# A change to a kernel

A Trainium2 kernel in raw Bass. Each change is traced through the code before it is run; then its result is given, and at the end why.

## The inputs

From the reference program:

~~~python
D_MODEL = 1024
BATCH = 1
SEQ = 512
DEPTH = 2
N_MIXERS = 2
D_FF = 2816
EPS = 1e-6
A_HEADS = 4
A_DK = 128
A_DV = 256
A_QK = A_HEADS * A_DK
A_V = A_HEADS * A_DV
A_CONV = 4
A_CHUNK = 64
A_PROJ = 2 * A_QK + 2 * A_V + 2 * A_HEADS
B_HEADS = 4
B_DH = 128
B_DV = 2 * B_DH
B_QK = B_HEADS * 2 * B_DH
B_V = B_HEADS * B_DV
B_PROJ = 2 * B_QK + B_V
ROPE_THETA = 500000.0
ROPE_DIM = B_DH // 4
Q_BLOCK = 128
N_A = (DEPTH + 1) // 2
N_B = DEPTH // 2
kernel_name = "hybrid_mlstm_diffattn_macaron_adaln"
_drawn_inputs = setup_inputs
def setup_inputs(seed: int = 0) -> dict:
    key = jax.random.key(seed)
    ks = jax.random.split(key, 24)
    f32 = jnp.float32
    def nrm(k, shape, scale):
        return jax.random.normal(k, shape, f32) * scale
    x = nrm(ks[0], (BATCH, SEQ, D_MODEL), 1.0)
    c = nrm(ks[1], (BATCH, D_MODEL), 1.0)
    offs = jax.random.randint(ks[2], (BATCH, 1), 0, 1024, dtype=jnp.int32)
    positions = (offs + jnp.arange(SEQ, dtype=jnp.int32)[None, :]).astype(jnp.int32)
    ada_w = nrm(ks[3], (DEPTH, D_MODEL, 9 * D_MODEL), 0.3 * D_MODEL ** -0.5)
    ada_base = jnp.zeros((DEPTH, 3, 3, D_MODEL), f32).at[:, :, 2, :].set(1.0)
    ada_b = (ada_base + nrm(ks[4], (DEPTH, 3, 3, D_MODEL), 0.02)).reshape(DEPTH, 9 * D_MODEL)
    norm_g = 1.0 + nrm(ks[5], (DEPTH, 3, D_MODEL), 0.02)
    ffn_w13 = nrm(ks[6], (DEPTH, 2, D_MODEL, 2 * D_FF), D_MODEL ** -0.5)
    ffn_w2 = nrm(ks[7], (DEPTH, 2, D_FF, D_MODEL), D_FF ** -0.5)
    a_w_in = nrm(ks[8], (N_A, D_MODEL, A_PROJ), D_MODEL ** -0.5)
    a_conv_w = nrm(ks[9], (N_A, A_CONV, 2 * A_QK), A_CONV ** -0.5)
    a_conv_b = nrm(ks[10], (N_A, 2 * A_QK), 0.02)
    i_bias = nrm(ks[11], (N_A, A_HEADS), 0.1)
    f_bias = jnp.linspace(3.0, 6.0, A_HEADS, dtype=f32)[None, :] + nrm(ks[12], (N_A, A_HEADS), 0.1)
    a_b_if = jnp.concatenate([i_bias, f_bias], axis=-1)
    a_norm_g = 1.0 + nrm(ks[13], (N_A, A_V), 0.02)
    a_w_out = nrm(ks[14], (N_A, A_V, D_MODEL), A_V ** -0.5)
    b_w_in = nrm(ks[15], (N_B, D_MODEL, B_PROJ), D_MODEL ** -0.5)
    b_lam = nrm(ks[16], (N_B, 4, B_DH), 0.1)
    b_norm_g = 1.0 + nrm(ks[17], (N_B, B_DV), 0.02)
    b_w_out = nrm(ks[18], (N_B, B_V, D_MODEL), B_V ** -0.5)
    final_g = 1.0 + nrm(ks[19], (D_MODEL,), 0.02)
    return {"x": x, "c": c, "positions": positions, "ada_w": ada_w, "ada_b": ada_b,
            "norm_g": norm_g, "ffn_w13": ffn_w13, "ffn_w2": ffn_w2,
            "a_w_in": a_w_in, "a_conv_w": a_conv_w, "a_conv_b": a_conv_b, "a_b_if": a_b_if,
            "a_norm_g": a_norm_g, "a_w_out": a_w_out,
            "b_w_in": b_w_in, "b_lam": b_lam, "b_norm_g": b_norm_g, "b_w_out": b_w_out,
            "final_g": final_g}
def setup_inputs(seed=0):
    import zlib
    import numpy as np
    out = dict(_drawn_inputs(seed))
    spreads = {}
    factors = {'a_conv_b': 8.0, 'a_norm_g': 12.773, 'b_norm_g': 23.937, 'final_g': 7.907}
    for name, (base, spread) in spreads.items():
        noise = np.random.default_rng([zlib.crc32(name.encode()), seed]).standard_normal(out[name].shape)
        drawn = base * np.exp(spread * noise) if base else spread * noise
        out[name] = __import__('jax').numpy.asarray(drawn.astype(out[name].dtype))
    for name, factor in factors.items():
        out[name] = (out[name] * factor).astype(out[name].dtype)
    return out
~~~

## The kernel

This version passes the check below. Parts that the changes do not touch are left out, as marked.

~~~python
import math
from contextlib import ExitStack
import numpy as np
import concourse.bass as bass
from concourse import mybir
F32 = mybir.dt.float32
F32R = mybir.dt.float32r
I32 = mybir.dt.int32
ALU = mybir.AluOpType
ACT = mybir.ActivationFunctionType
AX = mybir.AxisListType
P = 128
D = 1024
S = 512
FF = 2816
KT = D // P
FT = FF // P
ST = S // P
HEADS = 4
DK = 128
DV = 256
# ... lines 22 to 30 left out
SLOTS = 4
# ... lines 32 to 34 left out
N13 = 2 * FT
# ... lines 36 to 42 left out
U_F2 = U_F1 + UNITS_FFN
U_B = U_F2 + UNITS_FFN
# ... lines 45 to 56 stand in the diff
N_FFN = (0, 2, 3, 5)
SQUARES = (KT + 1, KT + 4, KT + 1, KT + 1, KT + 4, KT + 1)
SQ_BASE = tuple(sum(SQUARES[:r]) for r in range(SUBS))
# ... lines 60 to 62 left out
Q_A_OUT = 32
Q_B_OUT = 88
# ... lines 65 to 80 left out
        scale = 2.0 ** (10 - math.floor(math.log2(rest)))
# ... lines 82 to 85 left out
def build_trunk(nc, xT, cols, gate_bias, rope_rows, positions, ada, w13, w2, wa, wb, out):
    ctx = ExitStack()
    with ctx:
        def sem(name):
            return ctx.enter_context(nc.semaphore(name))
# ... lines 91 to 93 left out
        def place(name, shape, dt=F32):
            offset = top[0]
            top[0] += (int(np.prod(shape[1:])) * 4 + 31) // 32 * 32
            return at(name, shape, dt, offset)
# ... lines 98 to 103 left out
        buf = [place(f"buf{i}", [P, S]) for i in range(2)]
# ... lines 105 to 119 left out
        ones = place("ones", [P, P])
        ident = place("ident", [P, P])
        mask_st = place("mask_st", [P, P])
        mask_ts = place("mask_ts", [P, P])
        select = place("select", [HEADS, HEADS, P])
# ... lines 125 to 130 stand in the diff
        lam_mul = place("lam_mul", [P, 2])
        lam_exp = place("lam_exp", [P, 2])
# ... lines 133 to 150 left out
        a_qk, a_v, a_o, a_h, neg_m, exp_m = carve(
            [("a_qk", [P, 8, S]), ("a_v", [P, ST, 1024]), ("a_o", [P, 8, S]), ("a_h", [P, 8, S]),
             ("neg_m", [P, HEADS, S]), ("exp_m", [P, HEADS, S])], region, region_end)
        rows = at("rows", [HEADS, 8, S], F32, region + 3 * 16384)
        WT_OFF = (0, 512, 896, 1152)
        a_wt = carve([("a_wt0", [P, 1280]), ("a_wt1", [P, 1280])], ada_region, region)
        b_qk, b_v, b_o, b_at0, b_at1, b_cos, b_sin, b_rot, b_tmp = carve(
            [("b_qk", [P, 16, S]), ("b_v", [P, ST, 1024]), ("b_o", [P, 8, S]),
             ("b_at0", [P, ST, S]), ("b_at1", [P, ST, S]),
             ("b_cos", [ROPE_DIM, S]), ("b_sin", [ROPE_DIM, S]), ("b_rot", [ROPE_DIM, S]),
             ("b_tmp", [ROPE_DIM, S])], region, region_end)
# ... lines 162 to 164 left out
        acc = ctx.enter_context(nc.psum_tensor("acc", [P, 4, S], F32))
        outp = ctx.enter_context(nc.psum_tensor("outp", [P, 2, S], F32))
        stat = ctx.enter_context(nc.psum_tensor("stat", [P, S], F32))
        aux = ctx.enter_context(nc.psum_tensor("aux", [P, S], F32))
# ... lines 169 to 171 left out
        unit_done = sem("unit_done")
        half_done = sem("half_done")
        acc_free = [sem(f"acc_free{i}") for i in range(4)]
        out_free = [sem(f"out_free{i}") for i in range(2)]
# ... lines 176 to 183 left out
        src_ready = sem("src_ready")
# ... lines 185 to 205 left out
        a_qk_ready = sem("a_qk_ready")
        f_arg_ready = sem("f_arg_ready")
        f_log_ready = sem("f_log_ready")
        m_rows_ready = sem("m_rows_ready")
        em_row_ready = sem("em_row_ready")
        u_turned = sem("u_turned")
        u_col_ready = sem("u_col_ready")
        spread_done = sem("spread_done")
        diag_ready = sem("diag_ready")
        decay_ready = sem("decay_ready")
# ... lines 216 to 223 stand in the diff
        s_done = sem("s_done")
# ... lines 225 to 229 left out
        b_sq_ready = sem("b_sq_ready")
        b_ss_done = sem("b_ss_done")
        stored = sem("stored")
# ... lines 233 to 240 stand in the diff
            return aux[:, 0:H2] if half == 0 else stat[:, H2:S]
# ... lines 242 to 351 left out
        def _(pe):
            def three(bank, a_hi, a_lo, b_hi, b_lo, start, stop):
                pe.matmul(bank, a_hi, b_hi, start=start, stop=False)
                pe.matmul(bank, a_hi, b_lo, start=False, stop=False)
# ... lines 356 to 364 stand in the diff
                    last = three(bank, *block_of(base % SLOTS, k), h_hi[:, k, :], h_lo[:, k, :],
                                 k == 0, k == KT - 1)
                last.then_inc(unit_done, 1)
            def first_group(U, T, n):
                for half in range(2):
                    t = tok(half)
                    for pair in range(2):
                        for k in range(KT):
                            if pair == 0:
                                pe.wait_ge(act_lo_ready, Q_IN[n] + 8 * half + k + 1)
# ... lines 375 to 381 stand in the diff
                                    last.then_inc(unit_done, 1)
                            if half == 0 and pair == 1 and k == KT // 2 - 1:
# ... lines 384 to 402 stand in the diff
                        s = u % SLOTS
# ... lines 404 to 410 stand in the diff
                                last = three(acc[:, tt, :], h_hi[:, k, t0:t0 + P], h_lo[:, k, t0:t0 + P],
                                             w_hi[s][:, kk * 512:kk * 512 + 512],
                                             w_lo[s][:, kk * 512:kk * 512 + 512],
                                             k == 0, k == KT - 1)
                        last.then_inc(unit_done, 1)
            def colsum(sums, n):
                for t in range(KT):
                    last = pe.matmul(aux[:, t:t + 1], sums[:, t * P:(t + 1) * P], ones[:, 0:1],
                                     start=True, stop=True)
                last.then_inc(colsum_done, 1)
            def norm_sum(n, half):
# ... lines 422 to 424 left out
                for j in (2 * half, 2 * half + 1):
                    t = slice(j * P, (j + 1) * P)
                    if r >= 0:
                        last = pe.matmul(stat[:, j:j + 1], sumsq[:, t], ones[:, 0:1], start=True, stop=True)
                        continue
                    for k in range(KT):
                        pe.wait_ge(sq_done, k + 1)
                        last = pe.matmul(stat[:, j:j + 1], x_sq[:, k, t], ones[:, 0:1],
# ... lines 433 to 438 left out
            def ffn(p, ada_first, ada_steps):
                U, T, W = U_FFN[p], T_FFN[p], U_FFN[p] + N13
# ... lines 441 to 447 stand in the diff
                            pe.wait_ge(ada_ready, ada_first + i - 1 + more)
# ... lines 449 to 490 left out
                out_tile(KT - 1, 0, tok(1), KT // 2, between=norm_first_half)
# ... lines 492 to 504 stand in the diff
                                         h_hi[:, k, t], h_lo[:, k, t], k == 0, k == KT - 1)
                        last.then_inc(unit_done if half else half_done, 1)
                        if half and s == 4:
                            norm_sum(n, 0)
                        if half and s == 5:
                            spread_rstd(n, 0)
            def mixer_a():
# ... lines 512 to 543 stand in the diff
                    pe.wait_ge(out_free[0], O_A[0] + h + 1)
                    pe.wait_ge(out_free[1], O_A[1] + h + 1)
# ... lines 546 to 552 stand in the diff
                            c0 = h * DV + d * P
# ... lines 554 to 570 stand in the diff
            def mixer_b():
# ... lines 572 to 585 stand in the diff
                def turn(n):
                    h, i = divmod(n, ST)
                    pe.wait_ge(p_ready, n + 1)
                    pe.wait_ge(out_free[n % 2], O_B[n % 2] + n // 2 + 1)
                    for j in range(i + 1):
                        last = pe.transpose(outp[:, n % 2, j * P:(j + 1) * P],
                                            b_p[n % 2][:, 0, j * P:(j + 1) * P], ident[:, :])
                    last.then_inc(turned, 1)
                def mix(h):
                    for j in range(2):
                        pe.wait_ge(out_free[j], O_B[j] + 1 + 2 * h + 2)
                    if h:
                        pe.wait_ge(b_o_ready, h)
                    for d, bank in enumerate((stat, aux)):
                        c0 = h * DV + d * P
                        for j in range(ST):
                            last = pe.matmul(bank[:, j * P:S], b_v[:, j, c0:c0 + P],
                                             b_at[h % 2][:, j, j * P:S], start=j == 0, stop=j == ST - 1)
                    last.then_inc(pv_done, 1)
                pe.wait_ge(rope_done, 16)
                for n in range(4 * HEADS + 2):
                    if n < 4 * HEADS:
                        scores(n)
                    if 1 <= n <= 4 * HEADS:
# ... lines 610 to 617 stand in the diff
            pe.wait_ge(lam_mul_ready, 1)
            pe.matmul(aux[:, 16:18], ones[:, :], lam_mul[:, :], start=True, stop=True).then_inc(lam_sum_done, 1)
# ... lines 620 to 633 left out
        def _(act):
            def high_part(base, more=0, n=1024):
                act.wait_ge(raw_loaded[base % RAWS], 16 * (base // RAWS + 1) + (16 // RAWS) * more)
                if base >= SLOTS:
                    act.wait_ge(unit_done, base + more - SLOTS + 1)
                act.activation(w_hi[base % SLOTS][:, 0:n], raw[base % RAWS][:, 0:n], ACT.Copy)\
                   .then_inc(hi_ready, 1)
# ... lines 641 to 672 left out
            def ffn(p):
                U, T, r = U_FFN[p], T_FFN[p], N_FFN[p]
                def step(i, more):
                    for j in range(2):
                        u, f = U + 4 * i + 2 * j, 2 * i + j
                        F = FT * p + f
                        act.wait_ge(unit_done, u + 1 + 4 * more)
                        if F >= 2:
                            act.wait_ge(g_lo_ready, F - 1 + 2 * more)
# ... lines 682 to 688 stand in the diff
                        high_part(u + 5, 4 * more)
# ... lines 690 to 701 left out
                def last_tile(half):
                    bank = 1 - half
# ... lines 704 to 711 left out
            def out_projection(U, T, r):
# ... lines 713 to 723 stand in the diff
            def mixer_a():
# ... lines 725 to 731 stand in the diff
                act.activation(rows[:, 5, :], rows[:, 3, :], ACT.Exp).then_inc(act_step, 1)
                act.wait_ge(act_step, 1)
                act.activation(rows[:, 6, :], rows[:, 5, :], ACT.Ln, bias=1.0).then_inc(f_log_ready, 1)
# ... lines 735 to 752 stand in the diff
                        u = u_col[:, 4 * j + h:4 * j + h + 1]
                        o = WT_OFF[j]
                        ins = act.activation(a_wt[h % 2][:, o:o + P], buf[h % 2][:, j * P:(j + 1) * P],
                                             ACT.Exp, bias=u)
                        if j < ST - 1:
# ... lines 758 to 771 stand in the diff
                    act.activation(squares[:, 2 * h:2 * h + 2, :], h_src[:, 2 * h:2 * h + 2, :], ACT.Square)\
                       .then_inc(sq_rdy, 1)
                for h in range(HEADS):
                    act.wait_ge(ss_done, h + 1)
                    act.activation(std[:, h, :], acc[:, h, :], ACT.Sqrt, bias=eps[:, 0:1], scale=1.0 / DV)\
                       .then_inc(acc_free[h], 1)
# ... lines 778 to 785 left out
            def mixer_b():
                U, T = U_B, T_B
                for t in range(16):
                    high_part(U + t + 4)
                    act.wait_ge(unit_done, U + t + 1)
                    act.activation(b_qk[:, t, :], acc[:, t % 4, :], ACT.Copy,
                                   scale=DK ** -0.5 if t < 8 else 1.0)\
# ... lines 793 to 798 left out
                def exps(n):
                    h, i = divmod(n, ST)
                    act.wait_ge(max_ready, n + 1)
                    if n >= 2:
# ... lines 803 to 809 stand in the diff
                def keep(n):
                    h, i = divmod(n, ST)
# ... lines 812 to 822 left out
                squares_and_roots(b_o, lambda h: act.wait_ge(b_o_ready, h + 1), b_qk, b_sq_ready, b_ss_done,
# ... lines 824 to 830 stand in the diff
            act.dma_start(rope_row[:, :], rope_rows).then_inc(small_loaded, 16)
# ... lines 832 to 834 left out
            for k in range(KT):
                act.activation(x_sq[:, k, :], x[:, k, :], ACT.Square).then_inc(sq_done, 1)
# ... lines 837 to 851 left out
        def _(dve):
            chain = [0]
            def link(ins):
                chain[0] += 1
                ins.then_inc(dve_step, 1)
                dve.wait_ge(dve_step, chain[0])
            def colv(name, k, n=1):
                return col[:, COLS[name] + k:COLS[name] + k + n]
            def lows(q, bias, make, t=slice(0, S)):
                def low(k):
                    dve.wait_ge(act_hi_ready, q + k + 1)
                    hi = h_hi[:, k, t].bitcast(F32)
                    if bias is None:
                        ins = dve.tensor_tensor(h_lo[:, k, t], buf[k % 2][:, t], hi, ALU.subtract)
# ... lines 866 to 924 left out
            def ada_half(sl, first, more=0):
                for k in range(first, first + 4):
# ... lines 927 to 931 left out
                    else:
                        dve.wait_ge(ada_used, a + 8 * more)
                        ins = dve.scalar_tensor_tensor(out=ada_acc[:, :], in0=ada_raw[k % 2][:, :],
# ... lines 935 to 937 left out
            def ffn(p, ada_first, ada_steps):
                U, T, r = U_FFN[p], T_FFN[p], N_FFN[p]
                def step(i, more, halves, evac):
                    for j in range(2):
# ... lines 942 to 948 stand in the diff
                        if isinstance(more, int):
# ... lines 950 to 960 left out
                done = 1
                if ada_steps > 1:
                    with dve.Fori(0, ada_steps - 1) as i:
                        step(1, i, True, True)
                    done = ada_steps
# ... lines 966 to 990 left out
            def out_projection(U, r):
                prepare_residual(r, 1.0)
                for o in range(4):
                    dve.wait_ge(unit_done, U + o + 1)
                    residual(r, o, o, acc[:, o % 4, :], acc_free[o % 4])
                for o in range(4, KT):
                    dve.wait_ge(half_done, HALVES[r] + o - 4 + 1)
                    residual(r, o, o, acc[:, o % 4, tok(0)], acc_free[o % 4], tok(0))
                def second_half():
                    for o in range(4, KT):
                        dve.wait_ge(unit_done, U + o + 1)
                        residual(r, o + 4, o, acc[:, o % 4, tok(1)], acc_free[o % 4], tok(1))
                return second_half
# ... lines 1004 to 1009 left out
            def mixer_a():
                U, T = U_A, T_A
                for t in range(8):
# ... lines 1013 to 1018 left out
                    for back in range(1, TAPS):
                        ins = dve.scalar_tensor_tensor(out=y[:, back:S], in0=p[:, 0:S - back],
# ... lines 1021 to 1044 left out
                dve.tensor_tensor(R[5], R[1], R[3], ALU.add).then_inc(m_rows_ready, 1)
                v_evac(U + 9, a_v)
# ... lines 1047 to 1053 stand in the diff
                                      neg_m[:, h, :].rearrange("p (j k) -> p j k", k=P),
                                      mask_st[:, :].unsqueeze(1).broadcast_to([P, ST, P]), ALU.add)\
                       .then_inc(diag_ready, 1)
                def weights(h):
                    dve.wait_ge(decay_ready, h + 1)
                    for j in range(ST):
                        dve.wait_ge(st_done, 4 * h + j + 1)
                        w = a_wt[h % 2][:, WT_OFF[j]:WT_OFF[j] + S - j * P]
                        dve.scalar_tensor_tensor(out=w, in0=acc[:, j, 0:S - j * P], scalar=DK ** -0.5, in1=w,
                                                 op0=ALU.mult, op1=ALU.mult)\
# ... lines 1064 to 1070 stand in the diff
                    dve.wait_ge(dve_step, chain[0])
                    dve.tensor_tensor(rstd[:, :], aux[:, :], rstd[:, :], ALU.max).then_inc(den_read, 1)
                    dve.wait_ge(den_read, h + 1)
                    link(dve.reciprocal(sq[:, :], rstd[:, :]))
# ... lines 1075 to 1100 stand in the diff
                C, Sn, A, B = b_cos[:, :], b_sin[:, :], b_rot[:, :], b_tmp[:, :]
# ... lines 1102 to 1113 left out
                dve.tensor_scalar(Sn, A, rope_row[:, 1:2], None, ALU.mult).then_inc(trig_arg, 1)
                link(dve.scalar_tensor_tensor(out=B, in0=A, scalar=-1.0, in1=A, op0=ALU.mult, op1=ALU.min))
                dve.tensor_scalar(C, B, math.pi / 2, None, ALU.add).then_inc(trig_arg, 1)
            def mixer_b():
                U, T = U_B, T_B
                trig_tables()
# ... lines 1120 to 1126 stand in the diff
                    chain[0] += 1
                    link(dve.tensor_tensor(b_rot[:, :], b_rot[:, :], b_sin[:, :], ALU.mult))
                    dve.tensor_tensor(q, b_tmp[:, :], b_rot[:, :], ALU.add).then_inc(rope_done, 1)
# ... lines 1130 to 1133 left out
                        chain[0] += 1
# ... lines 1135 to 1141 stand in the diff
                    link(dve.tensor_reduce(row_max[:, n % 2, :], acc[:, b:b + 2, 0:(i + 1) * P], AX.X, ALU.max))
                    dve.tensor_scalar(neg_max[:, n % 2, :], row_max[:, n % 2, :], -1.0, None, ALU.mult)\
                       .then_inc(max_ready, 1)
                def combine(n):
                    h, i = divmod(n, ST)
# ... lines 1147 to 1153 stand in the diff
                    dve.scalar_tensor_tensor(out=pr[:, 0, 0:N], in0=pr[:, 0, 0:N], scalar=inv[:, 0:1],
                                             in1=pr[:, 1, 0:N], op0=ALU.mult, op1=ALU.add).then_inc(p_ready, 1)
                def keep(h):
                    dve.wait_ge(pv_done, h + 1)
                    dve.tensor_copy(b_o[:, 2 * h, :], stat[:, :]).then_inc(dve_step, 1)
# ... lines 1159 to 1168 left out
                        keep((n - 6) // 4)
# ... lines 1170 to 1176 stand in the diff
                                             op0=ALU.mult, op1=ALU.mult).then_inc(src_ready, 1)
                lows(Q_B_OUT, None, make)
                return out_projection(U + 24, 4)
            for j in range(2):
                dve.memset(outp[:, j, :], 0.0).then_inc(out_free[j], 1)
# ... lines 1182 to 1190 left out
            for sl, sums in enumerate((ada_acc, early_acc)):
                for k in range(KT):
# ... lines 1193 to 1197 left out
                    else:
                        dve.wait_ge(early_used, n)
                        ins = dve.scalar_tensor_tensor(out=sums[:, :], in0=early_ada[:, n, :],
# ... lines 1201 to 1273 left out
~~~

## The check

Each version is built for the chip and then run in the instruction-level simulator with its race detector on. The run must end, and the outputs must be finite and agree with the reference within bounds. A version can fail by a data race, a semaphore race, a deadlock, NaN or inf, wrong values, a read of memory that it has not written, or a refusal by the build. The simulator fills memory that was never written with NaN and refuses most reads of bytes that still belong to an earlier tile.

## Change 1, to the kernel above

~~~diff
--- before.py
+++ after.py
@@ -45,12 +45,17 @@
 U_F3 = U_B + UNITS_B
 U_END = U_F3 + UNITS_FFN
 U_FFN = (U_F0, U_F1, U_F2, U_F3)
-T_A = N13
-T_F1 = T_A + 64
-T_F2 = T_F1 + N13
-T_B = T_F2 + N13
-T_F3 = T_B + 72
-T_FFN = (0, T_F1, T_F2, T_F3)
+def more_uses(before, *uses):
+    return tuple(b + u for b, u in zip(before, uses))
+T_F0 = (0, 0, 0, 0)
+T_A = more_uses(T_F0, *[N13 // 4] * 4)
+T_A_OUT = more_uses(T_A, 10, 10, 10, 10)
+T_F1 = more_uses(T_A_OUT, 3, 3, 3, 3)
+T_F2 = more_uses(T_F1, *[N13 // 4] * 4)
+T_B = more_uses(T_F2, *[N13 // 4] * 4)
+T_B_OUT = more_uses(T_B, 15, 15, 15, 15)
+T_F3 = more_uses(T_B_OUT, 3, 3, 3, 3)
+T_FFN = (T_F0, T_F1, T_F2, T_F3)
 O_FFN = ((0, 0), (9, 8), (14, 12), (27, 24))
 O_A = (5, 4)
 O_B = (19, 16)
@@ -125,6 +130,9 @@
         eps = place("eps", [P, 1])
         std_col = place("std_col", [P, ST])
         inv_col = place("inv_col", [P, ST])
+        head_std = place("head_std", [P, HEADS * ST])
+        head_inv = place("head_inv", [P, HEADS * ST])
+        ag_col = place("ag_col", [P, 8])
         rows_one = place("rows_one", [HEADS, S])
         gbias = place("gbias", [HEADS, 2])
         rope_row = place("rope_row", [ROPE_DIM, 2])
@@ -216,8 +224,14 @@
         st_done = sem("st_done")
         av_done = sem("av_done")
         den_read = sem("den_read")
+        a_o_ready = sem("a_o_ready")
+        gated_ready = sem("gated_ready")
         a_sq_ready = sem("a_sq_ready")
         a_ss_done = sem("a_ss_done")
+        a_std_ready = sem("a_std_ready")
+        a_inv_ready = sem("a_inv_ready")
+        a_inv_spread = sem("a_inv_spread")
+        a_factor_ready = sem("a_factor_ready")
         trig_arg = sem("trig_arg")
         trig_ready = sem("trig_ready")
         rope_done = sem("rope_done")
@@ -233,8 +247,8 @@
         dve_step = sem("dve_step")
         act_step = sem("act_step")
         pool_step = sem("pool_step")
-        def read_out(eng, use):
-            eng.wait_ge(acc_free[use % 4], use // 4 + 1)
+        def read_out(eng, T, n):
+            eng.wait_ge(acc_free[n % 4], T[n % 4] + n // 4 + 1)
         def tok(half):
             return slice(half * H2, (half + 1) * H2)
         def rstd_bank(half):
@@ -356,9 +370,9 @@
                 return pe.matmul(bank, a_lo, b_hi, start=False, stop=stop)
             def block_of(s, n):
                 return w_hi[s][:, n * P:(n + 1) * P], w_lo[s][:, n * P:(n + 1) * P]
-            def take_acc(use):
-                if use >= 4:
-                    pe.wait_ge(acc_free[use % 4], use // 4)
+            def take_acc(T, n):
+                if T[n % 4] + n // 4:
+                    pe.wait_ge(acc_free[n % 4], T[n % 4] + n // 4)
             def unit(base, more, bank):
                 pe.wait_ge(lo_ready, base + more + 1)
                 for k in range(KT):
@@ -375,7 +389,7 @@
                             for s in (2 * pair, 2 * pair + 1):
                                 if half == 0 and k == 0:
                                     pe.wait_ge(lo_ready, U + s + 1)
-                                    take_acc(T + s)
+                                    take_acc(T, s)
                                 last = three(acc[:, s, t], *block_of((U + s) % SLOTS, k),
                                              h_hi[:, k, t], h_lo[:, k, t], k == 0, k == KT - 1)
                                 if half == 1 and k == KT - 1:
@@ -384,19 +398,21 @@
                                 spread_rstd(n, 1)
                         if half == 0 and pair == 0 and n:
                             norm_sum(n, 1)
-            def out_first_group(U, T, q):
+            def out_first_group(U, T, q, before):
                 for s, k in [(s, k) for k in range(KT - 2) for s in range(4)] + \
                             [(s, k) for s in range(4) for k in range(KT - 2, KT)]:
                     if s == 0:
+                        if k in before:
+                            before[k]()
                         pe.wait_ge(act_lo_ready, q + k + 1)
                     if k == 0:
                         pe.wait_ge(lo_ready, U + s + 1)
-                        take_acc(T + s)
+                        take_acc(T, s)
                     last = three(acc[:, s, :], *block_of((U + s) % SLOTS, k),
                                  h_hi[:, k, :], h_lo[:, k, :], k == 0, k == KT - 1)
                     if k == KT - 1:
                         last.then_inc(unit_done, 1)
-            def v_groups(U, T):
+            def v_groups(U, T, first):
                 for half in range(2):
                     for m in range(4):
                         u = U + 4 * half + m
@@ -404,7 +420,7 @@
                         pe.wait_ge(lo_ready, u + 1)
                         for tt in range(ST):
                             if m == 0:
-                                take_acc(T + 4 * half + tt)
+                                take_acc(T, first + 4 * half + tt)
                             for kk in range(2):
                                 k = 2 * m + kk
                                 t0 = tt * P
@@ -441,7 +457,7 @@
                 first_group(U, T, N_FFN[p])
                 def step(i, more, with_ada):
                     for k in range(4):
-                        pe.wait_ge(acc_free[k], T // 4 + i + more)
+                        pe.wait_ge(acc_free[k], T[k] + i + more)
                         unit(U + 4 * i + k, 4 * more, acc[:, k, :])
                         if k == 1 and with_ada:
                             pe.wait_ge(ada_used, 8 * (ada_first - EARLY + i + more))
@@ -492,13 +508,12 @@
                 if p == 3:
                     norm_sum(n, 1)
                     spread_rstd(n, 1)
-            def out_projection(U, T, q, n):
-                out_first_group(U, T, q)
+            def out_projection(U, T, q, n, before):
+                out_first_group(U, T, q, before)
                 for half in range(2):
                     t = tok(half)
                     for s in range(4, 8):
-                        use = T + s + 4 * half
-                        take_acc(use)
+                        take_acc(T, s + 4 * half)
                         pe.wait_ge(lo_ready, U + s + 1)
                         for k in range(KT):
                             last = three(acc[:, s % 4, t], *block_of((U + s) % SLOTS, k),
@@ -512,32 +527,25 @@
                 U, T = U_A, T_A
                 first_group(U, T, 1)
                 for s in range(4, 8):
-                    take_acc(T + s)
+                    take_acc(T, s)
                     unit(U + s, 0, acc[:, s % 4, :])
                 pe.wait_ge(ada_ready, EARLY + ADA_F0)
                 unit(U + 8, 0, aux[:, :])
-                v_groups(U + 9, T + 8)
-                for s in range(8):
-                    take_acc(T + 16 + s)
-                    unit(U + 17 + s, 0, acc[:, s % 4, :])
-                pe.wait_ge(m_rows_ready, 1)
-                for j in range(ST):
-                    last = pe.transpose(stat[:, 4 * j:4 * j + 4], rows[:, 2, j * P:(j + 1) * P],
-                                        ident[0:HEADS, 0:HEADS])
-                last.then_inc(u_turned, 1)
-                for h in range(HEADS):
-                    take_acc(T + 24 + h)
-                    pe.matmul(acc[:, h, :], select[:, h, :], rows[:, 4, :], start=True, stop=True)\
-                      .then_inc(spread_done, 1)
-                pe.wait_ge(em_row_ready, 1)
-                for h in range(HEADS):
-                    take_acc(T + 28 + h)
-                    pe.matmul(acc[:, h, :], select[:, h, :], rows[:, 6, :], start=True, stop=True)\
-                      .then_inc(spread_done, 1)
-                pe.wait_ge(a_qk_ready, 8)
+                v_groups(U + 9, T, 8)
+                def o_tile(t):
+                    if t == 0:
+                        pe.wait_ge(u_col_ready, 1)
+                    else:
+                        pe.wait_ge(a_o_ready, t)
+                    unit(U + 17 + t, 0, stat[:, :])
+                def spread_row(row, first):
+                    for h in range(HEADS):
+                        take_acc(T, first + h)
+                        pe.matmul(acc[:, h, :], select[:, h, :], rows[:, row, :], start=True, stop=True)\
+                          .then_inc(spread_done, 1)
                 def scores(h):
                     for j in range(ST):
-                        take_acc(T + 32 + 4 * h + j)
+                        take_acc(T, 24 + 4 * h + j)
                         pe.matmul(acc[:, j, 0:S - j * P], a_qk[:, 4 + h, j * P:(j + 1) * P],
                                   a_qk[:, h, j * P:S], start=True, stop=True).then_inc(st_done, 1)
                 def mix(h):
@@ -546,7 +554,7 @@
                     if h:
                         pe.wait_ge(den_read, h)
                     for j in range(ST):
-                        read_out(pe, T + 32 + 4 * h + j)
+                        read_out(pe, T, 24 + 4 * h + j)
                         w = a_wt[h % 2][:, WT_OFF[j]:WT_OFF[j] + S - j * P]
                         pe.matmul(aux[:, j * P:S], ones[:, :], w, start=j == 0, stop=j == ST - 1)
                         for d in range(2):
@@ -554,17 +562,61 @@
                             last = pe.matmul(outp[:, d, j * P:S], a_v[:, j, c0:c0 + P], w,
                                              start=j == 0, stop=j == ST - 1)
                     last.then_inc(av_done, 1)
+                def head_sum(h, bank):
+                    pe.wait_ge(a_sq_ready, h + 1)
+                    for j in range(ST):
+                        for d in range(2):
+                            last = pe.matmul(bank[:, ST * h + j:ST * h + j + 1],
+                                             a_qk[:, 4 * d + h, j * P:(j + 1) * P], ones[:, 0:1],
+                                             start=d == 0, stop=d == 1)
+                    last.then_inc(a_ss_done, 1)
+                def spread_inverse(h, bank):
+                    pe.wait_ge(a_inv_ready, h + 1)
+                    pe.matmul(bank, ones[:, :], neg_m[:, h, :], start=True, stop=True)\
+                      .then_inc(a_inv_spread, 1)
+                pe.wait_ge(m_rows_ready, 1)
+                for j in range(ST):
+                    last = pe.transpose(stat[:, 4 * j:4 * j + 4], rows[:, 2, j * P:(j + 1) * P],
+                                        ident[0:HEADS, 0:HEADS])
+                last.then_inc(u_turned, 1)
+                spread_row(4, 16)
+                o_tile(0)
+                pe.wait_ge(em_row_ready, 1)
+                spread_row(6, 20)
+                pe.wait_ge(a_qk_ready, 8)
                 scores(0)
-                for h in range(HEADS):
-                    if h + 1 < HEADS:
-                        scores(h + 1)
-                    mix(h)
-                head_sums(a_qk, T + 48, a_sq_ready, a_ss_done)
-                out_projection(U + 25, T + 52, Q_A_OUT, 2)
-            def head_sums(squares, T, ready, done):
+                o_tile(1)
+                scores(1)
+                mix(0)
+                o_tile(2)
+                scores(2)
+                o_tile(3)
+                mix(1)
+                o_tile(4)
+                scores(3)
+                o_tile(5)
+                mix(2)
+                o_tile(6)
+                take_acc(T, 40 + 2)
+                head_sum(0, acc[:, 2, :])
+                head_sum(1, acc[:, 2, :])
+                o_tile(7)
+                for h in range(2):
+                    take_acc(T, 40 + h)
+                    spread_inverse(h, acc[:, h, :])
+                pe.wait_ge(a_std_ready, 2)
+                head_sum(2, acc[:, 2, :])
+                mix(3)
+                take_acc(T, 40 + 3)
+                spread_inverse(2, acc[:, 3, :])
+                pe.wait_ge(a_factor_ready, 3)
+                pe.wait_ge(a_std_ready, 3)
+                out_projection(U + 25, T_A_OUT, Q_A_OUT, 2,
+                               {3: lambda: head_sum(3, aux), 5: lambda: spread_inverse(3, aux[:, :])})
+            def head_sums(squares, T, first, ready, done):
                 for h in range(HEADS):
                     pe.wait_ge(ready, h + 1)
-                    take_acc(T + h)
+                    take_acc(T, first + h)
                     pe.matmul(acc[:, h, :], ones[:, :], squares[:, 2 * h, :], start=True, stop=False)
                     pe.matmul(acc[:, h, :], ones[:, :], squares[:, 2 * h + 1, :], start=False, stop=True)\
                       .then_inc(done, 1)
@@ -572,14 +624,14 @@
                 U, T = U_B, T_B
                 first_group(U, T, 4)
                 for s in range(4, 16):
-                    take_acc(T + s)
+                    take_acc(T, s)
                     unit(U + s, 0, acc[:, s % 4, :])
-                v_groups(U + 16, T + 16)
+                v_groups(U + 16, T, 16)
                 def scores(n):
                     h, i = divmod(n, ST)
                     for c in range(2):
-                        use = T + 24 + 2 * n + c
-                        take_acc(use)
+                        use = 24 + 2 * n + c
+                        take_acc(T, use)
                         pe.matmul(acc[:, use % 4, 0:(i + 1) * P], b_qk[:, 2 * h + c, i * P:(i + 1) * P],
                                   b_qk[:, 8 + 2 * h + c, 0:(i + 1) * P], start=True, stop=True)\
                           .then_inc(s_done, 1)
@@ -610,8 +662,8 @@
                         turn(n - 1)
                     if n >= 5 and (n - 5) % 4 == 0:
                         mix((n - 5) // 4)
-                head_sums(b_qk, T + 56, b_sq_ready, b_ss_done)
-                out_projection(U + 24, T + 60, Q_B_OUT, 5)
+                head_sums(b_qk, T, 56, b_sq_ready, b_ss_done)
+                out_projection(U + 24, T_B_OUT, Q_B_OUT, 5, {})
             pe.wait_ge(pool_consts, 6)
             norm_sum(0, 0)
             norm_sum(0, 1)
@@ -682,7 +734,7 @@
                         act.activation(buf[j][:, :], acc[:, 2 * j, :], ACT.Silu)\
                            .then_inc(acc_free[2 * j], 1)
                         high_part(u + 4, 4 * more)
-                        act.wait_ge(acc_free[2 * j + 1], T // 4 + i + 1 + more)
+                        act.wait_ge(acc_free[2 * j + 1], T[2 * j + 1] + i + 1 + more)
                         dst = g_hi[:, f, :] if isinstance(more, int) else \
                             g_hi[:, bass.ds(2 * more + f, 1), :].rearrange("p a s -> p (a s)")
                         act.activation(dst, buf[j][:, :], ACT.Copy).then_inc(g_hi_ready, 1)
@@ -713,11 +765,11 @@
                 act.preload_act_table(ACT.Sqrt)
                 for o in range(4):
                     high_part(U + o + 4)
-                    read_out(act, T + o)
+                    read_out(act, T, o)
                     square(r, o, x[:, o, :])
                 def last_tiles(half):
                     for o in range(4, KT):
-                        read_out(act, T + o + 4 * half)
+                        read_out(act, T, o + 4 * half)
                         square(r, o + 4 * half, x[:, o, tok(half)], tok(half))
                 last_tiles(0)
                 return lambda: last_tiles(1)
@@ -725,7 +777,7 @@
                 U, T = U_A, T_A
                 for t in range(8):
                     high_part(U + t + 4)
-                    read_out(act, T + t)
+                    read_out(act, T, t)
                     act.activation(a_qk[:, t, :], buf[t % 2][:, :], ACT.Silu).then_inc(a_qk_ready, 1)
                 high_part(U + 12)
                 act.wait_ge(f_arg_ready, 1)
@@ -735,18 +787,15 @@
                 v_evac(U + 9, a_v)
                 act.wait_ge(m_rows_ready, 1)
                 act.activation(rows[:, 6, :], rows[:, 5, :], ACT.Exp, scale=-1.0).then_inc(em_row_ready, 1)
-                for t in range(8):
-                    act.wait_ge(unit_done, U + 17 + t + 1)
-                    act.activation(a_o[:, t, :], acc[:, t % 4, :], ACT.Sigmoid).then_inc(acc_free[t % 4], 1)
-                    high_part(U + 17 + t + 4)
-                for n, dst in ((0, neg_m), (1, exp_m)):
+                def keep_rows(n, dst):
                     for h in range(HEADS):
                         act.wait_ge(spread_done, 4 * n + h + 1)
                         act.activation(dst[:, h, :], acc[:, h, :], ACT.Copy).then_inc(acc_free[h], 1)
-                act.wait_ge(u_col_ready, 1)
-                for h in range(HEADS):
+                def o_gate(t):
+                    act.wait_ge(unit_done, U + 17 + t + 1)
+                    act.activation(a_o[:, t, :], stat[:, :], ACT.Tanh, scale=0.5).then_inc(a_o_ready, 1)
+                def decays(h):
                     act.wait_ge(diag_ready, h + 1)
-                    read_out(act, T + 24 + h)
                     if h >= 2:
                         act.wait_ge(av_done, h - 1)
                     for j in range(ST):
@@ -758,14 +807,60 @@
                             ins = act.activation(a_wt[h % 2][:, o + P:o + S - j * P],
                                                  neg_m[:, h, (j + 1) * P:S], ACT.Exp, bias=u)
                     ins.then_inc(decay_ready, 1)
-                act.wait_ge(st_done, 16)
-                def wait_head(h):
+                def head_square(h):
                     for d in range(2):
                         act.wait_ge(out_free[d], O_A[d] + 1 + h + 1)
-                squares_and_roots(a_h, wait_head, a_qk, a_sq_ready, a_ss_done, exp_m)
+                    act.activation(a_qk[:, h:h + 5:4, :], a_h[:, 2 * h:2 * h + 2, :], ACT.Square)\
+                       .then_inc(a_sq_ready, 1)
+                def head_root(h, n, bank):
+                    act.wait_ge(a_ss_done, h + n)
+                    cs = slice(ST * h, ST * (h + n))
+                    act.activation(head_std[:, cs], bank[:, cs], ACT.Sqrt, bias=eps[:, 0:1], scale=1.0 / DV)\
+                       .then_inc(a_std_ready, n)
+                def keep_factor(h, bank):
+                    act.wait_ge(a_inv_spread, h + 1)
+                    act.activation(exp_m[:, h, :], bank, ACT.Copy).then_inc(a_factor_ready, 1)
+                keep_rows(0, neg_m)
+                decays(0)
+                o_gate(0)
+                high_part(U + 21)
+                keep_rows(1, exp_m)
+                decays(1)
+                o_gate(1)
+                high_part(U + 22)
+                decays(2)
+                o_gate(2)
+                high_part(U + 23)
+                head_square(0)
+                o_gate(3)
+                high_part(U + 24)
+                decays(3)
+                o_gate(4)
+                high_part(U + 25)
+                head_square(1)
+                o_gate(5)
+                high_part(U + 26)
+                o_gate(6)
+                high_part(U + 27)
+                head_square(2)
+                head_root(0, 2, acc[:, 2, :])
+                high_part(U + 28)
+                keep_factor(0, acc[:, 0, :])
+                keep_factor(1, acc[:, 1, :])
+                head_root(2, 1, acc[:, 2, :])
+                o_gate(7)
+                act.preload_act_table(ACT.Sqrt)
                 for k in range(KT):
                     split_high(Q_A_OUT + k, k)
-                return out_projection(U + 25, T + 52, 1)
+                    if k == 1:
+                        keep_factor(2, acc[:, 3, :])
+                    if k == 3:
+                        head_square(3)
+                    if k == 4:
+                        head_root(3, 1, aux)
+                    if k == 5:
+                        keep_factor(3, aux[:, :])
+                return out_projection(U + 25, T_A_OUT, 1)
             def squares_and_roots(h_src, wait_head, squares, sq_rdy, ss_done, std):
                 for h in range(HEADS):
                     wait_head(h)
@@ -803,7 +898,7 @@
                         act.wait_ge(turned, n - 1)
                         act.wait_ge(p_ready, n - 1)
                     for c in range(2):
-                        b = (T + 24 + 2 * n + c) % 4
+                        b = (24 + 2 * n + c) % 4
                         act.activation(b_p[n % 2][:, c, 0:(i + 1) * P], acc[:, b, 0:(i + 1) * P], ACT.Exp,
                                        bias=neg_max[:, n % 2, c:c + 1], accum_out=row_sum[:, n % 2, c:c + 1])\
                            .then_inc(acc_free[b], 1)
@@ -824,7 +919,7 @@
                                   b_at0)
                 for k in range(KT):
                     split_high(Q_B_OUT + k, k)
-                return out_projection(U + 24, T + 60, 4)
+                return out_projection(U + 24, T_B_OUT, 4)
             act.dma_start(col[:, :], cols).then_inc(col_loaded, 16)
             act.dma_start(x[:, :, :], xT).then_inc(x_loaded, 16)
             act.dma_start(gbias[:, :], gate_bias).then_inc(small_loaded, 16)
@@ -942,7 +1037,7 @@
                         u, f = U + 4 * i + 2 * j, 2 * i + j
                         F = FT * p + f
                         dve.wait_ge(unit_done, u + 2 + 4 * more)
-                        dve.wait_ge(acc_free[2 * j], T // 4 + i + 1 + more)
+                        dve.wait_ge(acc_free[2 * j], T[2 * j] + i + 1 + more)
                         dve.tensor_tensor(buf[j][:, :], buf[j][:, :], acc[:, 2 * j + 1, :], ALU.mult)\
                            .then_inc(acc_free[2 * j + 1], 1)
                         dve.wait_ge(g_hi_ready, F + 1 + 2 * more)
@@ -1047,7 +1142,7 @@
                 dve.wait_ge(u_turned, 1)
                 dve.tensor_copy(u_col[:, :], stat[:, 0:ST * HEADS]).then_inc(u_col_ready, 1)
                 def diagonal(h):
-                    read_out(dve, T + 24 + h)
+                    read_out(dve, T, 16 + h)
                     if h >= 2:
                         dve.wait_ge(decay_ready, h - 1)
                     dve.tensor_tensor(buf[h % 2][:, :].rearrange("p (j k) -> p j k", k=P),
@@ -1064,7 +1159,7 @@
                            .then_inc(acc_free[j], 1)
                 def heads_out(h):
                     dve.wait_ge(av_done, h + 1)
-                    read_out(dve, T + 28 + h)
+                    read_out(dve, T, 20 + h)
                     dve.scalar_tensor_tensor(out=rstd[:, :], in0=aux[:, :], scalar=-1.0, in1=exp_m[:, h, :],
                                              op0=ALU.mult, op1=ALU.max).then_inc(dve_step, 1)
                     chain[0] += 1
@@ -1075,26 +1170,52 @@
                     for d in range(2):
                         dve.tensor_tensor(a_h[:, 2 * h + d, :], outp[:, d, :], sq[:, :], ALU.mult)\
                            .then_inc(out_free[d], 1)
+                def gated(t):
+                    dve.wait_ge(a_o_ready, t + 1)
+                    dve.scalar_tensor_tensor(out=a_o[:, t, :], in0=a_o[:, t, :], scalar=1.0,
+                                             in1=a_h[:, t, :], op0=ALU.add, op1=ALU.mult)\
+                       .then_inc(gated_ready, 1)
+                def inverse(h):
+                    cs = slice(ST * h, ST * h + ST)
+                    dve.wait_ge(a_std_ready, h + 1)
+                    link(dve.reciprocal(head_inv[:, cs], head_std[:, cs]))
+                    dve.tensor_tensor(neg_m[:, h, :].rearrange("p (j k) -> p j k", k=P),
+                                      ident[:, :].unsqueeze(1).broadcast_to([P, ST, P]),
+                                      head_inv[:, cs].unsqueeze(2).broadcast_to([P, ST, P]), ALU.mult)\
+                       .then_inc(a_inv_ready, 1)
+                link(dve.tensor_scalar(ag_col[:, :], colv("a_norm_g", 0, 8), 0.5, None, ALU.mult))
                 diagonal(0)
                 diagonal(1)
-                for h in range(HEADS):
-                    weights(h)
-                    if h + 2 < HEADS:
-                        diagonal(h + 2)
-                    if h >= 1:
-                        heads_out(h - 1)
-                heads_out(HEADS - 1)
+                weights(0)
+                diagonal(2)
+                weights(1)
+                diagonal(3)
+                heads_out(0)
+                weights(2)
+                heads_out(1)
+                weights(3)
+                gated(0)
+                gated(1)
+                heads_out(2)
+                inverse(0)
+                inverse(1)
+                for t in range(2, 6):
+                    gated(t)
                 def make(t):
                     h = t // 2
-                    if t % 2 == 0:
-                        read_out(dve, T + 48 + h)
-                        link(dve.reciprocal(neg_m[:, h, :], exp_m[:, h, :]))
-                    dve.wait_ge(out_free[t % 2], O_A[t % 2] + 1 + h + 1)
-                    link(dve.scalar_tensor_tensor(out=buf[t % 2][:, :], in0=a_h[:, t, :],
-                                                  scalar=colv("a_norm_g", t), in1=neg_m[:, h, :],
-                                                  op0=ALU.mult, op1=ALU.mult))
-                    dve.tensor_tensor(buf[t % 2][:, :], buf[t % 2][:, :], a_o[:, t, :], ALU.mult)\
-                       .then_inc(src_ready, 1)
+                    if t == 2:
+                        inverse(2)
+                    if t == 4:
+                        heads_out(3)
+                    if t == 6:
+                        gated(6)
+                        gated(7)
+                        inverse(3)
+                    dve.wait_ge(a_factor_ready, h + 1)
+                    dve.wait_ge(gated_ready, t + 1)
+                    dve.scalar_tensor_tensor(out=buf[t % 2][:, :], in0=a_o[:, t, :],
+                                             scalar=ag_col[:, t:t + 1], in1=exp_m[:, h, :],
+                                             op0=ALU.mult, op1=ALU.mult).then_inc(src_ready, 1)
                 lows(Q_A_OUT, None, make)
                 return out_projection(U + 25, 1)
             def trig_tables():
@@ -1120,7 +1241,7 @@
                 dve.wait_ge(trig_ready, 2)
                 swap = [(n + HALF) % ROPE_DIM for n in range(ROPE_DIM)]
                 for t in range(16):
-                    read_out(dve, T + t)
+                    read_out(dve, T, t)
                     q = b_qk[0:ROPE_DIM, t, :]
                     link(dve.stream_shuffle(b_rot[:, :], q, swap))
                     dve.tensor_tensor(b_tmp[:, :], q, b_cos[:, :], ALU.mult).then_inc(dve_step, 1)
@@ -1135,7 +1256,7 @@
                 v_evac(U + 16, b_v)
                 def maxima(n):
                     h, i = divmod(n, ST)
-                    b = (T + 24 + 2 * n) % 4
+                    b = (24 + 2 * n) % 4
                     dve.wait_ge(s_done, 2 * n + 2)
                     diag = acc[:, b:b + 2, i * P:(i + 1) * P]
                     link(dve.tensor_tensor(diag, diag, mask_ts[:, :].unsqueeze(1).broadcast_to([P, 2, P]), ALU.add))
@@ -1147,7 +1268,7 @@
                     N = (i + 1) * P
                     inv, pr = row_inv[:, n % 2, :], b_p[n % 2]
                     for c in range(2):
-                        read_out(dve, T + 24 + 2 * n + c)
+                        read_out(dve, T, 24 + 2 * n + c)
                     link(dve.reciprocal(inv, row_sum[:, n % 2, :]))
                     link(dve.tensor_tensor(inv[:, 1:2], inv[:, 1:2], neg_lam[:, :], ALU.mult))
                     link(dve.tensor_scalar(pr[:, 1, 0:N], pr[:, 1, 0:N], inv[:, 1:2], None, ALU.mult))
@@ -1170,7 +1291,7 @@
                 def make(t):
                     h = t // 2
                     if t % 2 == 0:
-                        read_out(dve, T + 56 + h)
+                        read_out(dve, T, 56 + h)
                         link(dve.reciprocal(b_at1[:, h, :], b_at0[:, h, :]))
                     dve.scalar_tensor_tensor(out=buf[t % 2][:, :], in0=b_o[:, t, :],
                                              scalar=bg_col[:, t % 2:t % 2 + 1], in1=b_at1[:, h, :],
~~~

### Trace

1. Inventory, in diff order:
   - `T_*` become per-bank tuples of `acc_free` counts.
   - New SBUF: `head_std`, `head_inv`, `ag_col`. Seven new semaphores.
   - `read_out` and `take_acc` take `(T, n)`; all callers follow.
   - `out_first_group` gains `before` hooks.
   - PE mixer A: output-gate tiles go to `stat` and interleave with scores and mixes. Head sums become token columns in `acc` bank 2 or `aux`. Inverses are spread from diagonals in `neg_m`.
   - ACT: Sigmoid becomes Tanh, `squares_and_roots` is split per head, and `exp_m` receives the factors.
   - DVE: `gated`, `inverse`, a new `make`.
   - Mixer B changes only in counting.

2. Bank counts. N13 = 44 gives 11 per bank for each FFN. Mixer A: 8 tiles, 8 v uses, spreads 16..23 and scores 24..39 make 40 uses, so `more_uses(T_A, 10, ...)` is right. Indices 40..43 wait for T+10, and their readers never increment `acc_free`; the next users need other guards (step 6). An out projection has 4+8 uses, 3 per bank. Mixer B has 16+8+32+4 = 60, 15 per bank. The dropped T in `(24 + 2 * n + c) % 4` was a multiple of 4, so the banks are unchanged.

3. `stat`. The transposes land there and DVE copies them under `u_col_ready`. `o_tile(0)` waits for that, and `o_tile(t)` for `a_o_ready` ≥ t, which `o_gate(t-1)` raises on reading `stat`. Weight slots: `high_part(U + 21)` needs `unit_done` U+18, which is gate tile 0, already awaited by `o_gate(0)`. A middle one, U+25, needs tile 4. U+28 needs tile 7, which needs only `o_gate(6)` and part U+24. All eight parts remain, in order.

4. ACT no longer waits on `u_col_ready`. Can `decays(0)` read `u_col` early? It waits for `diag_ready` 1, raised by DVE after the copy and after the linked `ag_col` instruction. The Trainium skill states that VectorE's queue is strict FIFO, and `link` waits for a completion behind the copy. Covered. `neg_m` is covered through `acc_free[h]` before `diagonal(h)`.

5. First loop by hand. `spread_row(4,16)` needs T+4; `keep_rows(0)` makes T+5. `spread_row(6,20)` needs T+5; `keep_rows(1)` makes T+6. `scores(0)` needs T+6, `weights(0)` makes T+7, `scores(1)` needs T+7, and `mix(0)` reads after T+7. `decays(2)` needs `av_done` 1, and PE reaches `mix(0)` after `weights(0)`. Middle: `o_tile(3)` needs `o_gate(2)`, which follows `decays(2)`; `decays(3)` needs `av_done` 2; `mix(1)` needs only `heads_out(0)` and `weights(1)`. `scores(3)` needs `weights(2)`, hence decay 3. `heads_out(2)` needs `mix(2)`, issued before tile 6. No cycle here.

6. Untracked uses. `take_acc(T, 40 + 2)` awaits `weights(3)`. `head_sum(0)` and `head_sum(1)` fill columns 0..7 of bank 2, each column's pair closing before the next opens. `head_root(0, 2, ...)` reads them; `head_sum(2)` waits for `a_std_ready` 2. Banks 0, 1 and 3 receive inverses 0, 1, 2. Before the out projection PE waits for `a_factor_ready` 3 (banks 0, 1, 3 read) and `a_std_ready` 3 (bank 2 read). The missing increments are replaced by these two lines.

7. `a_qk` as a squares buffer, with `st_done` 16 gone. `h:h + 5:4` selects tiles h and h+4, the q and k of head h. `head_square(h)` waits for `out_free` from `heads_out(h)`, behind `av_done` h+1, behind `scores(h)`. Head 3 gives 3 and 7, within 8. `head_sum` reads `4 * d + h`, the same tiles.

8. Tail, searched for a cycle. Lows are partly hidden; reusing `buf[t % 2]` means low(t-2) precedes make(t). make(2) issues `inverse(2)`, needing root 2, which precedes ACT's loop. `keep_factor(2)` follows split 1, and DVE needs no later split. make(4) runs `heads_out(3)` after `mix(3)`; `head_square(3)` follows split 3. PE's hook at k=3 awaits `a_sq_ready` 4 having consumed lows 0..2 only. `head_root(3)` follows split 4; make(6) runs `inverse(3)`; the hook at k=5 spreads it after low 4. `keep_factor(3)` follows split 5. make(6) needs at most splits 4 and 5, both earlier. It drains.

9. `aux`. `mix(3)` writes it, `heads_out(3)` reads it, `a_sq_ready` 4 follows, then `head_sum(3, aux)`. ACT's root reads, `a_std_ready` 4, `inverse(3)`, `a_inv_ready` 4, then the overwrite. Closed at both handovers.

10. Same-engine reads of `a_h` in `gated`, which lost the `out_free` wait. Tiles 0,1: `heads_out(1)` contains links after the writes of `heads_out(0)`. Tiles 2,3: links in `heads_out(2)`. Tiles 4,5: the link in `inverse(0)`. Tiles 6,7: no link precedes `gated(6)`, but low(4) waits for `act_hi_ready` of k=4, which rests on `src_ready` 5 from make(4), behind `heads_out(3)`. `make` itself waits for `gated_ready` t+1.

11. Overwrites. `inverse(h)` writes `neg_m` h after decay h was consumed by `weights(h)`. `keep_factor(h)` writes `exp_m` h behind `a_inv_spread`, itself behind `heads_out(h)`. `rows` shares bytes with `a_h`, but PE reads rows 2, 4, 6 before `scores(0)`. `buf` 0 and 1 were last read in decays 2 and 3, both awaited.

12. Values. sigmoid = 0.5(tanh(x/2)+1); `scale=0.5`, `+1.0` and `ag_col` = g/2 agree. Diagonal: ident[p,k]·inv[p,j]; ones times it gives inv of token j·128+k on all rows. The root uses ss/256 + eps. Tanh shares the Exp set by the Trainium skill.

13. Legality. `then_inc(a_std_ready, n)` with n = 2 is an unusual increment; the skill names 1 as the compute increment, but shows no build check. `inverse(0)` and `inverse(1)` both pass on that one increment, which is ordered. SBUF growth is 160 bytes. Hidden loads that reuse the `a_wt` bytes cannot be judged.

14. Weighing: no printed line yields a fault. Riskiest are the reads of banks 0..3 without `acc_free` increments, closed by `pe.wait_ge(a_factor_ready, 3)` and `pe.wait_ge(a_std_ready, 3)`. Remaining doubt lies in the increment of 2 and in unseen waits of the load queues. The forecast is a pass.

Verdict before the run: it passes the check (chance of passing: 80 in 100).

### Result

The version passed the check.

## Why change 1 passed

A near version deadlocked:

~~~text
DeadlockException: Deadlock detected!
simulate(): machine quiescent with 16 timeline(s) still parked — deadlock:
  Core 0: DVE waits for ACT, ACT waits for PE, PE waits for DVE.
  The program has branches, so an instruction said to be still to come may never run.
  Core 0: DVE is stuck at I-9331 (TensorTensor, kernel.py:959): act_hi_ready (Sem121) is 32 and must be >= 33. ACT I-7505 (Activation, kernel.py:696) would add 1, but comes 1 instruction after I-7503, where ACT is stuck; 79 more instructions would a
~~~

From that version to this one:

~~~diff
--- before.py
+++ after.py
@@ -851,7 +851,8 @@
                 o_gate(7)
                 act.preload_act_table(ACT.Sqrt)
-                keep_factor(2, acc[:, 3, :])
                 for k in range(KT):
                     split_high(Q_A_OUT + k, k)
+                    if k == 1:
+                        keep_factor(2, acc[:, 3, :])
                     if k == 3:
                         head_square(3)
~~~

The tightest place is the tail, where three engines hand inverse 2 round while ACT also makes the high parts that DVE consumes. DVE issues `inverse(2)` only in `make(2)`, after low(0), and low(0) waits for `act_hi_ready` at `Q_A_OUT` + 1 = 33. PE's `spread_inverse(2, acc[:, 3, :])` waits for that inverse, and ACT's `keep_factor(2, acc[:, 3, :])` waits for the spread.

In the near version ACT ran `keep_factor(2, ...)` before the first `split_high`. The message shows DVE at `act_hi_ready` 32, needing 33, and ACT stuck at I-7503, just before I-7505, which would add 1. The message quotes no source text and gives no line for I-7503, which is likely `keep_factor(2, ...)`; I-7505 is likely the first split, and PE's stop `pe.wait_ge(a_inv_ready, h + 1)` for h = 2.

Here `if k == 1:` puts the copy after splits 0 and 1. Of the factors, `make(0)` and `make(1)` need only factor 0 (`h = t // 2`), so both splits can run, low(0) passes, `make(2)` issues the inverse, and PE spreads it.

The deciding rule comes from the code and is confirmed by the message: an in-order queue must not wait for a value whose producer needs a later instruction of the same queue.

On a chip. No chip run of this version is shown, and a pass in the simulator leaves that open.

The trace in hindsight. The forecast was right. Step 8 decided it: "`keep_factor(2)` follows split 1, and DVE needs no later split". The near run confirms that dependence on the splits.

Step 1, "Seven new semaphores": six are added. Step 3, tile 7 "needs only `o_gate(6)` and part U+24": before `o_tile(7)` PE also passes `take_acc(T, 40 + 2)`, which awaits `weights(3)`, and two `head_sum` calls, which need `a_sq_ready` 2. Those are all issued without needing tile 7, so no cycle forms.

The pass settles the doubt about `then_inc(a_std_ready, n)` with n = 2 for this build and simulator, and that about the unseen load waits for this run. Steps 8 and 10 rest partly on left-out lines of `lows` and `split_high`.

To carry over. When per-head work is woven into a pipelined split loop on several in-order queues, trace each handed-over value back to its producer and check that none of its waits needs an instruction placed later on the waiting queue.
